# A change to a kernel

A Trainium2 kernel in Tile. Each change is traced through the code before it is run; then its result is given, and at the end why.

## The inputs

From the reference program:

~~~python
D_MODEL = 1024
BATCH = 1
SEQ = 512
DEPTH = 1
CTX_LEN = 256
GRID_W = 64
EPS = 1e-6
N_MOD = 9
D_FF = 2816
M_HEADS = 4
M_HD = 128
M_W = M_HEADS * M_HD
CONV_W = 3
CHUNK = 128
POOL_WINDOWS = (2, 4, 8, 16)
POOL_GROUPS = len(POOL_WINDOWS)
POOL_W = 512
POOL_GW = POOL_W // POOL_GROUPS
MIX_W = M_W + POOL_W
M_COLS = 3 * M_W + 4 * M_HEADS
IN_COLS = M_COLS + POOL_W
kernel_name = 'hybrid_mlstm_pool_macaron_dit'
_drawn_inputs = setup_inputs
def setup_inputs(seed: int = 0) -> dict:
    key = jax.random.key(seed)
    ks = jax.random.split(key, 24)
    nrm = lambda k, shape, s: jax.random.normal(k, shape, jnp.float32) * s
    f_base = jnp.linspace(3.0, 6.0, M_HEADS, dtype=jnp.float32)
    return {
        'x': nrm(ks[0], (BATCH, SEQ, D_MODEL), 1.0),
        'c': nrm(ks[1], (BATCH, D_MODEL), 1.0),
        'ctx': nrm(ks[2], (BATCH, CTX_LEN, D_MODEL), 1.0),
        'c_ctx': nrm(ks[3], (D_MODEL,), 1.0),
        'w_mod': nrm(ks[4], (DEPTH, D_MODEL, N_MOD * D_MODEL), D_MODEL ** -0.5),
        'b_mod': nrm(ks[5], (DEPTH, N_MOD * D_MODEL), 0.02),
        'norm_pre': 1.0 + nrm(ks[6], (DEPTH, 3, D_MODEL), 0.05),
        'norm_post': 1.0 + nrm(ks[7], (DEPTH, 3, D_MODEL), 0.05),
        'ffn_w_in': nrm(ks[8], (DEPTH, 2, D_MODEL, 2 * D_FF), D_MODEL ** -0.5),
        'ffn_w_out': nrm(ks[9], (DEPTH, 2, D_FF, D_MODEL), D_FF ** -0.5),
        'w_in': nrm(ks[10], (DEPTH, D_MODEL, IN_COLS), D_MODEL ** -0.5),
        'w_out': nrm(ks[11], (DEPTH, MIX_W, D_MODEL), MIX_W ** -0.5),
        'conv_w': nrm(ks[12], (DEPTH, CONV_W, M_W), CONV_W ** -0.5),
        'conv_b': nrm(ks[13], (DEPTH, M_W), 0.02),
        'w_q': nrm(ks[14], (DEPTH, M_HEADS, M_HD, M_HD), M_HD ** -0.5),
        'w_k': nrm(ks[15], (DEPTH, M_HEADS, M_HD, M_HD), M_HD ** -0.5),
        'i_bias': nrm(ks[16], (DEPTH, 2, M_HEADS), 0.1),
        'f_bias': f_base + nrm(ks[17], (DEPTH, 2, M_HEADS), 0.1),
        'head_norm': 1.0 + nrm(ks[18], (DEPTH, M_W), 0.05),
        'pool_w': nrm(ks[19], (DEPTH, POOL_GROUPS, POOL_GW, POOL_GW), POOL_GW ** -0.5),
        'pool_scale': 1.0 + nrm(ks[20], (DEPTH, POOL_W), 0.1),
    }
def setup_inputs(seed=0):
    import zlib
    import numpy as np
    out = dict(_drawn_inputs(seed))
    spreads = {}
    factors = {'conv_b': 4.894, 'i_bias': 8.0, 'head_norm': 4.97}
    for name, (base, spread) in spreads.items():
        noise = np.random.default_rng([zlib.crc32(name.encode()), seed]).standard_normal(out[name].shape)
        drawn = base * np.exp(spread * noise) if base else spread * noise
        out[name] = __import__('jax').numpy.asarray(drawn.astype(out[name].dtype))
    for name, factor in factors.items():
        out[name] = (out[name] * factor).astype(out[name].dtype)
    return out
~~~

## The kernel

This version passes the check below. Parts that the changes do not touch are left out, as marked.

~~~python
from contextlib import ExitStack
import concourse.bass as bass
import concourse.tile as tile
from concourse import mybir
from concourse._compat import with_exitstack
from concourse.masks import make_identity
F32 = mybir.dt.float32
F32R = mybir.dt.float32r
BF16 = mybir.dt.bfloat16
AF = mybir.ActivationFunctionType
ALU = mybir.AluOpType
PSUM = bass.MemoryType.PSUM
DRAM = bass.MemoryType.DRAM
P = 128
D = 1024
KD = D // P
DFF = 2816
NF = DFF // P
NCTX = 256
NLAT = 512
NT = NCTX + NLAT
NTT = NT // P
NH = 4
M_W = 512
GCOL = 3 * M_W
PCOL = GCOL + 16
EPS = 1e-6
WINDOWS = (2, 4, 8, 16)
GROWS, GW = 8, 64
HB = 16
@with_exitstack
def tile_layer(ctx: ExitStack, tc: tile.TileContext, x, c, ctxt, c_ctx, w_mod, b_mod, norm_pre, norm_post,
# ... lines 33 to 35 left out
    V, S, G, T = nc.vector, nc.scalar, nc.gpsimd, nc.tensor
    load = nc.sync.dma_start
    dbg = dbg or {}
    const = ctx.enter_context(tc.tile_pool(name="const", bufs=1))
    ypool = ctx.enter_context(tc.tile_pool(name="ypool", bufs=1))
    wpool = ctx.enter_context(tc.tile_pool(name="wpool", bufs=8))
    rpool = ctx.enter_context(tc.tile_pool(name="rpool", bufs=4))
    spool = ctx.enter_context(tc.tile_pool(name="spool", bufs=8))
    dpool = ctx.enter_context(tc.tile_pool(name="dpool", bufs=1, space=DRAM))
    ps_a = ctx.enter_context(tc.tile_pool(name="ps_a", bufs=4, space=PSUM))
    ps_z = ctx.enter_context(tc.tile_pool(name="ps_z", bufs=2, space=PSUM))
    ps_t = ctx.enter_context(tc.tile_pool(name="ps_t", bufs=2, space=PSUM))
    def pa():
        return ps_a.tile([P, 512], F32, tag="a", name="pa")
    def pz():
        return ps_z.tile([P, 512], F32, tag="z", name="pz")
    def pt():
        return ps_t.tile([P, 512], F32, tag="t", name="pt")
    def raw():
        return rpool.tile([P, D], F32, tag="raw", name="raw")
    def small(n=8):
        return spool.tile([P, 8], F32, tag="sm", name="sm")[:, 0:n]
    def sub_to(eng, out_ap, a, b):
        eng.tensor_tensor(out=out_ap, in0=a, in1=b, op=ALU.subtract)
    def split_w(src, pool=wpool, tag="win", lo_eng=V):
        hi = pool.tile([P, D], F32R, tag=tag, name=tag + "h")
        lo = pool.tile([P, D], F32R, tag=tag, name=tag + "l")
        S.copy(hi, src)
        sub_to(lo_eng, lo, src, hi.bitcast(F32))
        return hi, lo
    def mm3(out_ap, wh, wl, xh, xl, first, last):
        T.matmul(out_ap, lhsT=wh, rhs=xh, start=first, stop=False)
        T.matmul(out_ap, lhsT=wl, rhs=xh, start=False, stop=False)
        T.matmul(out_ap, lhsT=wh, rhs=xl, start=False, stop=last)
    def load_cols(w_ap, c0):
        r = raw()
        load(r.rearrange("p (k c) -> p k c", c=P), w_ap[:, c0:c0 + P].rearrange("(k p) c -> p k c", p=P))
        return r
    def kc(t, n=P):
        return t.rearrange("p (k c) -> p k c", c=n)
    ident = const.tile([P, P], F32, name="ident")
    make_identity(nc, ident)
    ones_r = const.tile([P, P], F32R, name="ones_r")
    ones = const.tile([P, P], F32, name="ones")
    V.memset(ones, 1.0)
    V.tensor_copy(ones_r, ones)
    mhalf = const.tile([P, 8], F32, name="mhalf")
    V.memset(mhalf, -0.5)
    sel4 = const.tile([4, 2], F32, name="sel4")
    V.tensor_add(sel4, ident[0:4, 0:2], ident[0:4, 2:4])
    prow = const.tile([64, P], F32, name="prow")
# ... lines 87 to 93 left out
    load(prow[60:64], pool_scale)
    ppc = pt()
    T.transpose(out=ppc[:, 0:64], in_=prow, identity=ident[0:64, 0:64])
    pcol = const.tile([P, 64], F32, name="pcol")
    V.tensor_copy(pcol, ppc[:, 0:64])
    sc = const.tile([P, 16], F32, name="sc")
    S.activation(out=sc, in_=pcol[:, 0:16], func=AF.Silu)
    sc4 = const.tile([P, KD, 4], F32R, name="sc4")
    sc_ks = sc.rearrange("p (s k) -> p k s", k=KD)
    V.tensor_copy(sc4[:, :, 0:2], sc_ks)
    V.tensor_sub(sc4[:, :, 2:4], sc_ks, sc4[:, :, 0:2].bitcast(F32))
    def rstd_of(ssq, n, inv):
        ms = small(n)
        G.tensor_scalar(out=ms, in0=ssq, scalar1=inv, scalar2=EPS, op0=ALU.mult, op1=ALU.add)
        r = small(n)
        G.tensor_tensor(out=r, in0=ms, in1=mhalf[:, 0:n], op=ALU.pow)
        return r
    yh = ypool.tile([P, KD, NT], F32R, name="yh")
    yl = ypool.tile([P, KD, NT], F32R, name="yl")
    rows = {}
    x1_d = [dpool.tile([P, D], F32, name=f"x1_{t}") for t in range(4)]
    x2_d = [dpool.tile([P, D], F32, name=f"x2_{t}") for t in range(4)]
    def bc_row(tl, key):
        load(tl, rows[key].partition_broadcast(P) if len(rows[key].shape) == 1 else rows[key].broadcast_to([P, D]))
        return tl
    def sumsq(src, junk):
        ssq = small(1)
        S.activation(out=junk, in_=src, func=AF.Square, accum_out=ssq)
        return ssq
    def ada_tile(t, z, xr, gc, store, nxt, junk):
        r = rstd_of(sumsq(z, junk), 1, 1.0 / D)
        V.scalar_tensor_tensor(out=z, in0=z, scalar=r, in1=gc, op0=ALU.mult, op1=ALU.mult)
        if nxt is None:
            V.tensor_add(z, z, xr)
            load(store, z)
            return
        V.tensor_add(z, z, xr)
        if store is not None:
            load(store, z)
        a, b = nxt
        r2 = rstd_of(sumsq(z, junk), 1, 1.0 / D)
        V.scalar_tensor_tensor(out=xr, in0=z, scalar=r2, in1=a, op0=ALU.mult, op1=ALU.mult)
        V.tensor_add(xr, xr, b)
        for q in range(2):
            p = pt()
            for j in range(4):
                k = 4 * q + j
                T.transpose(out=p[:, j * P:(j + 1) * P], in_=xr[:, k * P:(k + 1) * P], identity=ident)
            dst = yh[:, 4 * q:4 * q + 4, t * P:(t + 1) * P]
            S.copy(dst, kc(p))
            V.tensor_sub(yl[:, 4 * q:4 * q + 4, t * P:(t + 1) * P], kc(p), dst.bitcast(F32))
    def ffn(wi, wo_ap, blocks_of, tiles, c_lo, c_hi, pool, done, filler):
        ncol = c_hi - c_lo
        z = pool.tile([P, len(tiles), D], F32, tag="z", name="z", bufs=1)
        g = {}
        def in_f(f):
            ah, al = split_w(load_cols(wi, f * P))
            bh, bl = split_w(load_cols(wi, DFF + f * P), lo_eng=V)
            ah, al, bh, bl = kc(ah), kc(al), kc(bh), kc(bl)
            gh = pool.tile([P, ncol], F32R, tag="gh", name="gh", bufs=4)
            gl = pool.tile([P, ncol], F32R, tag="gl", name="gl", bufs=4)
            g[f] = (gh, gl)
            for c0, n in blocks_of(f):
                qa, qb = pa(), pa()
                for q, wh, wl in ((qa, ah, al), (qb, bh, bl)):
                    for k in range(KD):
                        mm3(q[:, 0:n], wh[:, k], wl[:, k], yh[:, k, c0:c0 + n], yl[:, k, c0:c0 + n],
                            k == 0, k == KD - 1)
                s = pool.tile([P, 512], F32, tag="s", name="s", bufs=2)
                S.activation(out=s[:, 0:n], in_=qa[:, 0:n], func=AF.Silu)
                V.tensor_mul(s[:, 0:n], s[:, 0:n], qb[:, 0:n])
                o = c0 - c_lo
                S.copy(gh[:, o:o + n], s[:, 0:n])
                V.tensor_sub(gl[:, o:o + n], s[:, 0:n], gh[:, o:o + n].bitcast(F32))
            filler()
        def out_g(fs, first, last):
            ws = []
            for f in fs:
                r = raw()
                load(r, wo_ap[f * P:(f + 1) * P, :])
                ws.append(split_w(r, pool=pool, tag="wo"))
            for i, t in enumerate(tiles):
                for h in range(2):
                    q = pz()
                    cols = slice(h * 512, (h + 1) * 512)
                    for j, f in enumerate(fs):
                        gh, gl = g[f]
                        wh, wl = ws[j]
                        ts = slice(t * P - c_lo, (t + 1) * P - c_lo)
                        mm3(q, gh[:, ts], gl[:, ts], wh[:, cols], wl[:, cols], j == 0, j == len(fs) - 1)
                    if first:
                        V.tensor_copy(z[:, i, cols], q)
                    else:
                        V.tensor_add(z[:, i, cols], z[:, i, cols], q)
                if last:
                    done(t, z[:, i, :])
        groups = [list(range(2 * i, min(NF, 2 * i + 2))) for i in range((NF + 1) // 2)]
        for f in groups[0]:
            in_f(f)
        for i, gr in enumerate(groups):
            if i + 1 < len(groups):
                for f in groups[i + 1]:
                    in_f(f)
            out_g(gr, i == 0, i == len(groups) - 1)
    with ExitStack() as sx:
        pool = sx.enter_context(tc.tile_pool(name="ffn1", bufs=6))
        def m4(dt=F32):
            return pool.tile([P, D], dt, tag="m4", name="m4")
        junk = pool.tile([P, D], BF16, name="junk", bufs=1)
        if True:
            xnT = pool.tile([P, KD, NT], F32, tag="z", name="xnT", bufs=1)
            for t in range(NTT):
                xt = m4()
                load(xt, ctxt[t * P:(t + 1) * P, :] if t < 2 else x[(t - 2) * P:(t - 1) * P, :])
                r = rstd_of(sumsq(xt, junk), 1, 1.0 / D)
                V.tensor_scalar_mul(xt, xt, r)
                for q in range(2):
                    p = pt()
                    for j in range(4):
                        k = 4 * q + j
                        T.transpose(out=p[:, j * P:(j + 1) * P], in_=xt[:, k * P:(k + 1) * P], identity=ident)
                    dst = xnT[:, 4 * q:4 * q + 4, t * P:(t + 1) * P]
                    if q:
                        V.tensor_copy(dst, kc(p))
                    else:
                        S.copy(dst, kc(p))
            ab = const.tile([P, 2, KD, 2], F32, name="ab")
            for q in range(4):
                pr = pz()
                rowt = spool.tile([4, 512], F32, tag="rowt", name="rowt", bufs=2)
                for ty in range(2):
                    for kh in range(2):
                        r = raw()
                        cs = ty * D + q * 256
                        load(kc(r, 256), w_mod[kh * 512:(kh + 1) * 512, cs:cs + 256].rearrange("(k p) c -> p k c", p=P))
                        wh, wl = split_w(r)
                        for j in range(4):
                            k = kh * 4 + j
                            o = pr[0:4, ty * 256:(ty + 1) * 256]
                            T.matmul(o, lhsT=sc4[:, k], rhs=kc(wh, 256)[:, j], start=(k == 0), stop=False)
                            T.matmul(o, lhsT=sc4[:, k], rhs=kc(wl, 256)[:, j], start=False, stop=(k == KD - 1))
                    V.tensor_copy(rowt[:, ty * 256:(ty + 1) * 256], pr[0:4, ty * 256:(ty + 1) * 256])
                pc = pt()
                for j in range(4):
                    T.matmul(pc[:, 2 * j:2 * j + 2], lhsT=rowt[:, j * P:(j + 1) * P], rhs=sel4, start=True, stop=True)
                pcv = pc[:, 0:8].rearrange("p (t k s) -> p t k s", t=2, k=2)
                ks = slice(2 * q, 2 * q + 2)
                bview = pcol[:, 16:32].rearrange("p (t k) -> p t k", t=2)
                for ty in range(2):
                    V.tensor_tensor(out=ab[:, ty, ks, :], in0=pcv[:, ty],
                                    in1=bview[:, ty, ks].rearrange("p (k o) -> p k o", o=1).broadcast_to([P, 2, 2]),
                                    op=ALU.add)
                V.scalar_tensor_tensor(out=ab[:, 1, ks, :], in0=ab[:, 1, ks, :], scalar=1.0,
                                       in1=pcol[:, 32 + 2 * q:34 + 2 * q].rearrange("p (k o) -> p k o", o=1).broadcast_to([P, 2, 2]),
                                       op0=ALU.add, op1=ALU.mult)
                for k in range(2 * q, 2 * q + 2):
                    for st, c0, n in ((1, 0, NCTX), (0, NCTX, NLAT)):
                        v = xnT[:, k, c0:c0 + n]
                        V.tensor_scalar(out=v, in0=v, scalar1=ab[:, 1, k, st:st + 1], scalar2=ab[:, 0, k, st:st + 1],
                                        op0=ALU.mult, op1=ALU.add)
                    S.copy(yh[:, k], xnT[:, k])
                    sub_to(G if k % 2 else V, yl[:, k], xnT[:, k], yh[:, k].bitcast(F32))
        def mod_steps():
            for blk, streams in ((2, (0, 1)), (3, (0, 1)), (4, (0, 1)), (5, (0,)), (6, (0,)), (7, (0,)), (8, (0,))):
                accs = {}
                for st in streams:
                    accs[st] = m4()
                    G.memset(accs[st], 0.0)
                    load(accs[st][0:1, :], b_mod[blk:blk + 1, :])
                for k in range(KD):
                    w = m4()
                    load(w, w_mod[k * P:(k + 1) * P, blk * D:(blk + 1) * D])
                    for st in streams:
                        V.scalar_tensor_tensor(out=accs[st], in0=w, scalar=sc[:, st * KD + k:st * KD + k + 1],
                                               in1=accs[st], op0=ALU.mult, op1=ALU.add)
                    yield
                j, ty = divmod(blk, 3)
                for st in streams:
                    ah, al = split_w(accs[st])
                    res = m4()
                    if ty:
                        gb = m4()
                        src = norm_pre if ty == 1 else norm_post
                        load(gb, src[j:j + 1, :].broadcast_to([P, D]))
                    for h in range(2):
                        cols = slice(h * 512, (h + 1) * 512)
                        p = pt()
                        T.matmul(p, lhsT=ones_r, rhs=ah[:, cols], start=True, stop=False)
                        T.matmul(p, lhsT=ones_r, rhs=al[:, cols], start=False, stop=True)
                        if ty == 0:
                            S.copy(res[:, cols], p)
                        elif ty == 1:
                            V.scalar_tensor_tensor(out=res[:, cols], in0=p, scalar=1.0, in1=gb[:, cols],
                                                   op0=ALU.add, op1=ALU.mult)
                        else:
                            V.scalar_tensor_tensor(out=res[:, cols], in0=p, scalar=(1.0 if j == 1 else 0.5),
                                                   in1=gb[:, cols], op0=ALU.mult, op1=ALU.mult)
                    row = dpool.tile([1, D], F32, name=f"row{blk}_{st}")
                    rows[(blk, st)] = row
                    load(row, res[0:1, :])
                    yield
        steps = mod_steps()
        def filler():
            for _ in range(4):
                next(steps, None)
        chain = {}
        def done1(t, z):
            if not chain:
                for _ in steps:
                    pass
                for st in (1, 0):
                    for blk in (2, 3, 4):
                        chain[(blk, st)] = bc_row(m4(), (blk, st))
            st = 1 if t < 2 else 0
            xr = raw()
            load(xr, ctxt[t * P:(t + 1) * P, :] if t < 2 else x[(t - 2) * P:(t - 1) * P, :])
            ada_tile(t, z, xr, chain[(2, st)], None if t < 2 else x1_d[t - 2],
                     (chain[(4, st)], chain[(3, st)]), junk)
        ffn(ffn_w_in[0], ffn_w_out[0], lambda f: ((0, 384), (384, 384)), range(NTT), 0, NT, pool, done1, filler)
    if "y1" in dbg:
        load(dbg["y1"], yh.bitcast(F32))
    with ExitStack() as sx:
        pool = sx.enter_context(tc.tile_pool(name="mix", bufs=1))
        def h4(dt=F32):
            return pool.tile([P, D], dt, tag="h4", name="h4", bufs=HB)
        vx = pool.tile([P, NTT, NH, P + 1], F32, name="vx")
# ... lines 320 to 335 left out
        gb = const.tile([P, 1], F32, name="gb")
# ... lines 337 to 342 left out
        wh, wl = split_w(rg)
        wh, wl = kc(wh), kc(wl)
        R = 64
        ir, fr, tr, rst, br, dr, mu = (h4() for _ in range(7))
        for c0, n in ((0, 384), (384, 384)):
# ... lines 348 to 355 left out
        V.scalar_tensor_tensor(out=t_, in0=f_, scalar=-1.0, in1=f_, op0=ALU.mult, op1=ALU.max)
        S.activation(out=t_, in_=t_, func=AF.Exp, scale=-1.0)
        S.activation(out=t_, in_=t_, func=AF.Ln, bias=ones[0:R, 0:1], scale=1.0)
        V.scalar_tensor_tensor(out=f_, in0=f_, scalar=0.0, in1=t_, op0=ALU.min, op1=ALU.subtract)
        def ch(tl, p0=0, p1=R):
            return tl[p0:p1, 0:NT].rearrange("p (c t) -> p c t", t=P)
        V.memset(rst[0:R, 0:NT], 1.0)
# ... lines 363 to 366 left out
        V.tensor_tensor_scan(out=br[lo, 0:NT], data0=rst[lo, 0:NT], data1=fr[lo, 0:NT], initial=0.0,
                             op0=ALU.mult, op1=ALU.add)
        V.tensor_tensor_scan(out=br[hi, 0:NT][:, ::-1], data0=rst[hi, 0:NT][:, ::-1], data1=fr[hi, 0:NT][:, ::-1],
                             initial=0.0, op0=ALU.mult, op1=ALU.add)
# ... lines 371 to 375 left out
        V.tensor_tensor_scan(out=mu[lo, 0:NT], data0=dr[lo, 0:NT], data1=ir[lo, 0:NT], initial=0.0,
                             op0=ALU.add, op1=ALU.max)
        V.tensor_tensor_scan(out=mu[hi, 0:NCTX][:, ::-1], data0=dr[hi, 0:NCTX][:, ::-1], data1=ir[hi, 0:NCTX][:, ::-1],
                             initial=0.0, op0=ALU.add, op1=ALU.max)
        V.tensor_tensor_scan(out=mu[hi, NCTX:NT][:, ::-1], data0=dr[hi, NCTX:NT][:, ::-1],
                             data1=ir[hi, NCTX:NT][:, ::-1], initial=mu[hi, 0:1], op0=ALU.add, op1=ALU.max)
        mc = const.tile([R, 18], F32, name="mc")
# ... lines 383 to 391 left out
        S.activation(out=mc[:, 6:12], in_=mc[:, 6:12], func=AF.Exp)
        V.tensor_sub(ch(tr), ch(ir), mcv[:, 12:18].broadcast_to([R, 6, P]))
        S.activation(out=t_, in_=t_, func=AF.Exp)
        V.tensor_copy(tr[R:2 * R, 0:NT], i_)
        LA = slice(NCTX, NT)
        V.tensor_add(br[0:R, LA], br[0:R, LA], mu[0:R, LA])
        S.activation(out=br[0:R, LA], in_=br[0:R, LA], func=AF.Exp, scale=-1.0)
        negmu = pool.tile([R, 2, NLAT], F32R, name="negmu")
# ... lines 400 to 402 left out
        tcol = pool.tile([P, 6, 2, 2, 4], F32, name="tcol")
# ... lines 404 to 411 left out
        gcol = pool.tile([P, 4, 2, 4], F32, name="gcol")
# ... lines 413 to 418 left out
        sel = pool.tile([R, 8], F32R, name="sel")
        bd = pool.tile([R, 8, 12], F32, name="bd")
# ... lines 421 to 427 left out
        cs_b = pool.tile([P, 8, 12], F32, name="cs_b")
        V.tensor_copy(cs_b.rearrange("p a b -> p (a b)"), p[:, 0:96])
        masks = pool.tile([P, 2, P], F32, name="masks")
        G.memset(masks, 1.0)
        G.affine_select(out=masks[:, 0], in_=masks[:, 0], pattern=[[1, P]], compare_op=ALU.is_ge, fill=0.0, base=0,
                        channel_multiplier=-1)
        G.affine_select(out=masks[:, 1], in_=masks[:, 1], pattern=[[-1, P]], compare_op=ALU.is_ge, fill=0.0, base=0,
                        channel_multiplier=1)
        wqk = pool.tile([P, 2, NH, P], F32, name="wqk")
        load(wqk[:, 0], w_q.rearrange("h d e -> d h e"))
        load(wqk[:, 1], w_k.rearrange("h d e -> d h e"))
        wp = pool.tile([P, NH, P], F32, name="wp")
        load(wp, pool_w.rearrange("g d e -> d g e"))
        mix = {}
        def to_mix(k, src):
            m = h4(F32R)
            S.copy(m[:, 0:512], src)
            V.tensor_sub(m[:, 512:1024], src, m[:, 0:512].bitcast(F32))
            mix[k] = m
        def project(q, wts, c0, n):
            wh, wl = wts
            for k in range(KD):
                mm3(q[:, 0:n], wh[:, k], wl[:, k], yh[:, k, c0:c0 + n], yl[:, k, c0:c0 + n], k == 0, k == KD - 1)
        def cols(c0):
            wh, wl = split_w(load_cols(w_in, c0))
            return kc(wh), kc(wl)
        PW = GW + 16
        def pool_front(g):
# ... lines 456 to 459 left out
            A = h4()[:, 0:GROWS * PW].rearrange("p (r c) -> p r c", c=PW)
# ... lines 461 to 465 left out
            def padd(o, a, b):
                G.tensor_tensor(out=o, in0=a, in1=b, op=ALU.add)
# ... lines 468 to 503 left out
        def pool_back(g, idh):
            q = pz()
            T.matmul(q, lhsT=wp[:, g], rhs=idh[:, 512:1024], start=True, stop=True)
            mf = idh[:, 0:512]
            S.activation(out=mf, in_=q, func=AF.Identity, scale=pcol[:, 60 + g:61 + g])
            to_mix(NH + g, mf)
        DKS = float(P) ** -0.5
        def head_front(h):
# ... lines 512 to 537 left out
            kn = pool.tile([P, 6, P], F32, tag="kn", name="kn", bufs=2)
# ... lines 539 to 553 left out
        def out_gate(h):
            wts = cols(2 * M_W + h * P)
            q = pa()
            project(q, wts, NCTX, NLAT)
            og = pool.tile([P, 512], F32, tag="og", name="og", bufs=2)
            S.activation(out=og, in_=q, func=AF.Tanh, scale=0.5)
            V.tensor_scalar(out=og, in0=og, scalar1=0.5, scalar2=0.5, op0=ALU.mult, op1=ALU.add)
            return og
        def core(h, fr_):
# ... lines 563 to 565 left out
            for d in range(2):
# ... lines 567 to 575 left out
                st = pool.tile([P, 5, P + 1], F32, tag="st", name="st", bufs=2)
# ... lines 577 to 596 left out
                for js, nn in ((range(0, 3), 3), (range(3, 4), 1)):
# ... lines 598 to 611 left out
                    for i, jj in enumerate(js):
# ... lines 613 to 617 left out
                        else:
                            V.scalar_tensor_tensor(out=hs[:, cs], in0=o, scalar=dn[:, jj:jj + 1], in1=hs[:, cs],
                                                   op0=ALU.mult, op1=ALU.add)
            return hm
        def head_back(h, hm, og):
            hs, mf = hm[:, 0:512], hm[:, 512:1024]
            ssq = small(4)
            for j in range(4):
                cs = slice(j * P, (j + 1) * P)
                S.activation(out=mf[:, cs], in_=hs[:, cs], func=AF.Square, accum_out=ssq[:, j:j + 1])
            r = rstd_of(ssq, 4, 1.0 / P)
            V.tensor_tensor(out=kc(hs), in0=kc(hs), in1=r.rearrange("p (c e) -> p c e", e=1).broadcast_to([P, 4, P]),
                            op=ALU.mult)
            q = pz()
            for j in range(4):
                cs = slice(j * P, (j + 1) * P)
                T.transpose(out=q[:, cs], in_=hs[:, cs], identity=ident)
            V.scalar_tensor_tensor(out=mf, in0=q, scalar=pcol[:, 56 + h:57 + h], in1=og, op0=ALU.mult, op1=ALU.mult)
            to_mix(h, mf)
        order_g = (3, 2, 1, 0)
        fr_q = [head_front(0)]
        pd = {order_g[0]: pool_front(order_g[0])}
        for h in range(NH):
            if h + 1 < NH:
                fr_q.append(head_front(h + 1))
            hm = core(h, fr_q.pop(0))
            og = out_gate(h)
# ... lines 645 to 648 left out
        junk = pool.tile([P, D], BF16, tag="kn", name="junk2", bufs=2)
        zt = [h4() for _ in range(4)]
        gc, a2, b2 = (bc_row(h4(), key) for key in ((5, 0), (7, 0), (6, 0)))
        korder = (7, 6, 0, 5, 1, 4, 2, 3)
        for half in range(2):
            cols = slice(half * 512, (half + 1) * 512)
            ws = {}
            for a in range(0, 8, 2):
                r = raw()
                for j in range(2):
                    k = korder[a + j]
                    load(r[:, j * 512:(j + 1) * 512], w_out[k * P:(k + 1) * P, cols])
                wh, wl = split_w(r)
                for j in range(2):
                    ws[korder[a + j]] = (kc(wh, 512)[:, j], kc(wl, 512)[:, j])
            def zmm(q, t, k):
                m = mix[k]
                mm3(q, m[:, t * P:(t + 1) * P], m[:, 512 + t * P:512 + (t + 1) * P], ws[k][0], ws[k][1],
                    k == korder[0], k == korder[-1])
            if half == 0:
                qs = [pa() for _ in range(4)]
                for k in korder:
                    for t in range(4):
                        zmm(qs[t], t, k)
                for t in range(4):
                    V.tensor_copy(zt[t][:, cols], qs[t])
            else:
                for t in range(4):
                    q = pa()
                    for k in korder:
                        zmm(q, t, k)
                    V.tensor_copy(zt[t][:, cols], q)
                    xr = raw()
                    load(xr, x1_d[t])
                    ada_tile(t + 2, zt[t], xr, gc, x2_d[t], (a2, b2), junk)
    with ExitStack() as sx:
        pool = sx.enter_context(tc.tile_pool(name="ffn2", bufs=6))
        junk = pool.tile([P, D], BF16, name="junk3", bufs=1)
        gc2 = pool.tile([P, D], F32, name="gc2", bufs=1)
        bc_row(gc2, (8, 0))
        def done2(t, z):
            xr = raw()
            load(xr, x2_d[t - 2])
            ada_tile(t, z, xr, gc2, out[(t - 2) * P:(t - 1) * P, :], None, junk)
        def blocks2(f):
            return ((NCTX, 256), (NCTX + 256, 256)) if f < 2 else ((NCTX, NLAT),)
        ffn(ffn_w_in[1], ffn_w_out[1], blocks2, range(2, NTT), NCTX, NT, pool, done2, lambda: None)
_INS = ['x', 'c', 'ctx', 'c_ctx', 'w_mod', 'b_mod', 'norm_pre', 'norm_post', 'ffn_w_in', 'ffn_w_out', 'w_in', 'w_out',
        'conv_w', 'conv_b', 'w_q', 'w_k', 'i_bias', 'f_bias', 'head_norm', 'pool_w', 'pool_scale']
_SHAPES = {
    'x': (NLAT, D), 'c': (KD, P), 'ctx': (NCTX, D), 'c_ctx': (KD, P), 'w_mod': (D, 9 * D), 'b_mod': (9, D),
    'norm_pre': (3, D), 'norm_post': (3, D), 'ffn_w_in': (2, D, 2 * DFF), 'ffn_w_out': (2, DFF, D),
    'w_in': (D, PCOL + 512), 'w_out': (D, D), 'conv_w': (12, P), 'conv_b': (4, P), 'w_q': (4, P, P),
    'w_k': (4, P, P), 'i_bias': (2, 4), 'f_bias': (2, 4), 'head_norm': (4, P), 'pool_w': (4, P, P),
    'pool_scale': (4, P),
}
def pool_inverse():
    import numpy as np
    def counts(n, win):
        lo, hi = win // 2, win - 1 - win // 2
        t = np.arange(n)
        return np.minimum(t + hi, n - 1) - np.maximum(t - lo, 0) + 1
    return np.stack([1.0 / np.outer(counts(GROWS, w), counts(GW, w)).reshape(-1) for w in WINDOWS]).astype(np.float32)
def kernel(**inputs):
# ... lines 713 to 719 left out
    def give(name, a):
        arrays[f"in_{name}_dram"] = a
        args.append(nc.dram_tensor(f"in_{name}_dram", a.shape, _mybir.dt.from_np(a.dtype), kind="ExternalInput").ap())
# ... lines 723 to 725 left out
    args.append(nc.dram_tensor("out_0_dram", (1, NLAT, D), F32, kind="ExternalOutput").ap())
# ... lines 727 to 731 left out
~~~

## The check

Each version is built for the chip and then run in the instruction-level simulator with its race detector on. The run must end, and the outputs must be finite and agree with the reference within bounds. A version can fail by a data race, a semaphore race, a deadlock, NaN or inf, wrong values, a read of memory that it has not written, or a refusal by the build. The simulator fills memory that was never written with NaN and refuses most reads of bytes that still belong to an earlier tile. Tile gives a tile its slot at its first write; tiles of one tag take their slots in the order in which the code first writes them, while other ready work may be reordered; a deadlock over slots is found when the kernel is built.

## Change 1, to the kernel above

~~~diff
--- before.py
+++ after.py
@@ -102,157 +102,216 @@
     sc_ks = sc.rearrange("p (s k) -> p k s", k=KD)
     V.tensor_copy(sc4[:, :, 0:2], sc_ks)
     V.tensor_sub(sc4[:, :, 2:4], sc_ks, sc4[:, :, 0:2].bitcast(F32))
-    def rstd_of(ssq, n, inv):
-        ms = small(n)
-        G.tensor_scalar(out=ms, in0=ssq, scalar1=inv, scalar2=EPS, op0=ALU.mult, op1=ALU.add)
+    def power(ms, n):
         r = small(n)
         G.tensor_tensor(out=r, in0=ms, in1=mhalf[:, 0:n], op=ALU.pow)
         return r
+    def square_to(ssq, src, junk):
+        S.activation(out=junk, in_=src, func=AF.Square, scale=D ** -0.5, accum_out=ssq)
+    def rstd1(src, junk):
+        ms = small(1)
+        square_to(ms, src, junk)
+        m2 = small(1)
+        G.tensor_scalar(out=m2, in0=ms, scalar1=EPS, scalar2=None, op0=ALU.add)
+        return power(m2, 1)
+    def rstd2(halves):
+        m2 = small(1)
+        G.tensor_scalar(out=m2, in0=halves[:, 0:1], scalar1=halves[:, 1:2], scalar2=EPS, op0=ALU.add, op1=ALU.add)
+        return power(m2, 1)
     yh = ypool.tile([P, KD, NT], F32R, name="yh")
     yl = ypool.tile([P, KD, NT], F32R, name="yl")
     rows = {}
     x1_d = [dpool.tile([P, D], F32, name=f"x1_{t}") for t in range(4)]
     x2_d = [dpool.tile([P, D], F32, name=f"x2_{t}") for t in range(4)]
-    def bc_row(tl, key):
-        load(tl, rows[key].partition_broadcast(P) if len(rows[key].shape) == 1 else rows[key].broadcast_to([P, D]))
-        return tl
-    def sumsq(src, junk):
-        ssq = small(1)
-        S.activation(out=junk, in_=src, func=AF.Square, accum_out=ssq)
-        return ssq
-    def ada_tile(t, z, xr, gc, store, nxt, junk):
-        r = rstd_of(sumsq(z, junk), 1, 1.0 / D)
+    def ada_tile(t, z, halves, xr, gc, store, nxt, junk):
+        r = rstd2(halves)
+        if nxt is None:
+            for h in range(2):
+                cs = slice(h * 512, (h + 1) * 512)
+                V.scalar_tensor_tensor(out=z[:, cs], in0=z[:, cs], scalar=r, in1=gc[:, cs], op0=ALU.mult, op1=ALU.mult)
+                V.tensor_add(z[:, cs], z[:, cs], xr[:, cs])
+                load(store[:, cs], z[:, cs])
+            return
         V.scalar_tensor_tensor(out=z, in0=z, scalar=r, in1=gc, op0=ALU.mult, op1=ALU.mult)
-        if nxt is None:
-            V.tensor_add(z, z, xr)
-            load(store, z)
-            return
         V.tensor_add(z, z, xr)
         if store is not None:
             load(store, z)
-        a, b = nxt
-        r2 = rstd_of(sumsq(z, junk), 1, 1.0 / D)
-        V.scalar_tensor_tensor(out=xr, in0=z, scalar=r2, in1=a, op0=ALU.mult, op1=ALU.mult)
-        V.tensor_add(xr, xr, b)
+        r2 = rstd1(z, junk)
+        V.tensor_scalar_mul(xr, z, r2)
+        scale, shift = nxt
+        ts = slice(t * P, (t + 1) * P)
+        yf = z if store is None else raw()
         for q in range(2):
             p = pt()
             for j in range(4):
                 k = 4 * q + j
                 T.transpose(out=p[:, j * P:(j + 1) * P], in_=xr[:, k * P:(k + 1) * P], identity=ident)
-            dst = yh[:, 4 * q:4 * q + 4, t * P:(t + 1) * P]
-            S.copy(dst, kc(p))
-            V.tensor_sub(yl[:, 4 * q:4 * q + 4, t * P:(t + 1) * P], kc(p), dst.bitcast(F32))
-    def ffn(wi, wo_ap, blocks_of, tiles, c_lo, c_hi, pool, done, filler):
-        ncol = c_hi - c_lo
-        z = pool.tile([P, len(tiles), D], F32, tag="z", name="z", bufs=1)
-        g = {}
-        def in_f(f):
-            ah, al = split_w(load_cols(wi, f * P))
-            bh, bl = split_w(load_cols(wi, DFF + f * P), lo_eng=V)
-            ah, al, bh, bl = kc(ah), kc(al), kc(bh), kc(bl)
-            gh = pool.tile([P, ncol], F32R, tag="gh", name="gh", bufs=4)
-            gl = pool.tile([P, ncol], F32R, tag="gl", name="gl", bufs=4)
-            g[f] = (gh, gl)
-            for c0, n in blocks_of(f):
-                qa, qb = pa(), pa()
-                for q, wh, wl in ((qa, ah, al), (qb, bh, bl)):
-                    for k in range(KD):
-                        mm3(q[:, 0:n], wh[:, k], wl[:, k], yh[:, k, c0:c0 + n], yl[:, k, c0:c0 + n],
-                            k == 0, k == KD - 1)
-                s = pool.tile([P, 512], F32, tag="s", name="s", bufs=2)
-                S.activation(out=s[:, 0:n], in_=qa[:, 0:n], func=AF.Silu)
-                V.tensor_mul(s[:, 0:n], s[:, 0:n], qb[:, 0:n])
-                o = c0 - c_lo
-                S.copy(gh[:, o:o + n], s[:, 0:n])
-                V.tensor_sub(gl[:, o:o + n], s[:, 0:n], gh[:, o:o + n].bitcast(F32))
-            filler()
-        def out_g(fs, first, last):
+            for j in range(4):
+                k = 4 * q + j
+                S.activation(out=yf[:, k * P:(k + 1) * P], in_=p[:, j * P:(j + 1) * P], func=AF.Identity,
+                             scale=scale[:, k:k + 1], bias=shift[:, k:k + 1])
+            ks = slice(4 * q, 4 * q + 4)
+            ysrc = kc(yf[:, q * 512:(q + 1) * 512])
+            S.copy(yh[:, ks, ts], ysrc)
+            V.tensor_sub(yl[:, ks, ts], ysrc, yh[:, ks, ts].bitcast(F32))
+    def bc_row(tl, key):
+        load(tl, rows[key].broadcast_to([P, D]))
+        return tl
+    def columns(name, keys):
+        n = len(keys)
+        crow = spool.tile([32, P], F32, tag="crow", name="crow", bufs=1)
+        for i, key in enumerate(keys):
+            load(crow[8 * i:8 * i + 8, :], rows[key].rearrange("o (k p) -> (o k) p", p=P))
+        p = pt()
+        T.transpose(out=p[:, 0:8 * n], in_=crow[0:8 * n, :], identity=ident[0:8 * n, 0:8 * n])
+        ccol = const.tile([P, 32], F32, tag=name, name=name)
+        V.tensor_copy(ccol[:, 0:8 * n], p[:, 0:8 * n])
+        return [ccol[:, 8 * i:8 * i + 8] for i in range(n)]
+    class Ffn:
+        def __init__(self, wi, wo_ap, tiles, c_lo, c_hi, pool, done, filler, junk):
+            self.wi, self.wo_ap, self.tiles, self.c_lo, self.pool = wi, wo_ap, tiles, c_lo, pool
+            self.done, self.filler, self.junk = done, filler, junk
+            self.ncol = c_hi - c_lo
+            self.g, self.w = {}, {}
+        def weights(self, f):
+            ah, al = split_w(load_cols(self.wi, f * P))
+            bh, bl = split_w(load_cols(self.wi, DFF + f * P))
+            self.w[f] = ((kc(ah), kc(al)), (kc(bh), kc(bl)))
+            self.g[f] = tuple(self.pool.tile([P, self.ncol], F32R, tag=n, name=n, bufs=4) for n in ("gh", "gl"))
+        def accumulate(self, f, c0, n, qs, ks):
+            for k in ks:
+                for q, (wh, wl) in zip(qs, self.w[f]):
+                    mm3(q[:, 0:n], wh[:, k], wl[:, k], yh[:, k, c0:c0 + n], yl[:, k, c0:c0 + n], k == 0, k == KD - 1)
+        def gate(self, f, c0, n, qs):
+            qa, qb = qs
+            gh, gl = self.g[f]
+            s = self.pool.tile([P, 512], F32, tag="s", name="s", bufs=2)
+            S.activation(out=s[:, 0:n], in_=qa[:, 0:n], func=AF.Silu)
+            V.tensor_mul(s[:, 0:n], s[:, 0:n], qb[:, 0:n])
+            o = c0 - self.c_lo
+            S.copy(gh[:, o:o + n], s[:, 0:n])
+            V.tensor_sub(gl[:, o:o + n], s[:, 0:n], gh[:, o:o + n].bitcast(F32))
+        def block(self, f, c0, n):
+            qs = (pa(), pa())
+            for i in range(2):
+                wh, wl = self.w[f][i]
+                for k in range(KD):
+                    mm3(qs[i][:, 0:n], wh[:, k], wl[:, k], yh[:, k, c0:c0 + n], yl[:, k, c0:c0 + n],
+                        k == 0, k == KD - 1)
+            self.gate(f, c0, n, qs)
+        def in_f(self, f, blocks):
+            self.weights(f)
+            for c0, n in blocks:
+                self.block(f, c0, n)
+            self.filler()
+        def out_g(self, fs, first, last):
             ws = []
             for f in fs:
                 r = raw()
-                load(r, wo_ap[f * P:(f + 1) * P, :])
-                ws.append(split_w(r, pool=pool, tag="wo"))
-            for i, t in enumerate(tiles):
+                load(r, self.wo_ap[f * P:(f + 1) * P, :])
+                ws.append(split_w(r, pool=self.pool, tag="wo"))
+            z = self.z
+            for i, t in enumerate(self.tiles):
+                halves = small(2)
                 for h in range(2):
                     q = pz()
                     cols = slice(h * 512, (h + 1) * 512)
                     for j, f in enumerate(fs):
-                        gh, gl = g[f]
+                        gh, gl = self.g[f]
                         wh, wl = ws[j]
-                        ts = slice(t * P - c_lo, (t + 1) * P - c_lo)
+                        ts = slice(t * P - self.c_lo, (t + 1) * P - self.c_lo)
                         mm3(q, gh[:, ts], gl[:, ts], wh[:, cols], wl[:, cols], j == 0, j == len(fs) - 1)
                     if first:
                         V.tensor_copy(z[:, i, cols], q)
                     else:
                         V.tensor_add(z[:, i, cols], z[:, i, cols], q)
+                    if last:
+                        square_to(halves[:, h:h + 1], z[:, i, cols], self.junk[:, cols])
                 if last:
-                    done(t, z[:, i, :])
-        groups = [list(range(2 * i, min(NF, 2 * i + 2))) for i in range((NF + 1) // 2)]
-        for f in groups[0]:
-            in_f(f)
-        for i, gr in enumerate(groups):
-            if i + 1 < len(groups):
-                for f in groups[i + 1]:
-                    in_f(f)
-            out_g(gr, i == 0, i == len(groups) - 1)
+                    self.done(t, z[:, i, :], halves)
+        def run(self, blocks_of, started=()):
+            groups = [list(range(2 * i, min(NF, 2 * i + 2))) for i in range((NF + 1) // 2)]
+            for i, gr in enumerate(groups):
+                for f in gr:
+                    if f not in started:
+                        self.in_f(f, blocks_of(f))
+                if i == 0:
+                    self.z = self.pool.tile([P, len(self.tiles), D], F32, tag="z", name="z", bufs=1)
+                else:
+                    self.out_g(groups[i - 1], i == 1, False)
+            self.out_g(groups[-1], False, True)
     with ExitStack() as sx:
         pool = sx.enter_context(tc.tile_pool(name="ffn1", bufs=6))
         def m4(dt=F32):
             return pool.tile([P, D], dt, tag="m4", name="m4")
         junk = pool.tile([P, D], BF16, name="junk", bufs=1)
-        if True:
-            xnT = pool.tile([P, KD, NT], F32, tag="z", name="xnT", bufs=1)
-            for t in range(NTT):
-                xt = m4()
-                load(xt, ctxt[t * P:(t + 1) * P, :] if t < 2 else x[(t - 2) * P:(t - 1) * P, :])
-                r = rstd_of(sumsq(xt, junk), 1, 1.0 / D)
-                V.tensor_scalar_mul(xt, xt, r)
-                for q in range(2):
-                    p = pt()
+        chain = {}
+        def done1(t, z, halves):
+            if not chain:
+                begin_chain()
+            st = 1 if t < 2 else 0
+            xr = raw()
+            load(xr, ctxt[t * P:(t + 1) * P, :] if t < 2 else x[(t - 2) * P:(t - 1) * P, :])
+            ada_tile(t, z, halves, xr, chain["g"][st], None if t < 2 else x1_d[t - 2], chain["y"][st], junk)
+        blocks1 = ((0, 384), (384, 384))
+        f1 = Ffn(ffn_w_in[0], ffn_w_out[0], range(NTT), 0, NT, pool, done1, lambda: filler(), junk)
+        xnT = pool.tile([P, KD, NT], F32, tag="z", name="xnT", bufs=1)
+        for t in range(NTT):
+            xt = m4()
+            load(xt, ctxt[t * P:(t + 1) * P, :] if t < 2 else x[(t - 2) * P:(t - 1) * P, :])
+            r = rstd1(xt, junk)
+            V.tensor_scalar_mul(xt, xt, r)
+            for q in range(2):
+                p = pt()
+                for j in range(4):
+                    k = 4 * q + j
+                    T.transpose(out=p[:, j * P:(j + 1) * P], in_=xt[:, k * P:(k + 1) * P], identity=ident)
+                S.copy(xnT[:, 4 * q:4 * q + 4, t * P:(t + 1) * P], kc(p))
+        ab = const.tile([P, 2, KD, 2], F32, name="ab")
+        early = [(0, blocks1[0], (pa(), pa())), (0, blocks1[1], (pa(), pa())), (1, blocks1[0], (pz(), pz()))]
+        for q in range(4):
+            pr = pt()
+            rowt = spool.tile([4, 512], F32, tag="rowt", name="rowt", bufs=2)
+            for ty in range(2):
+                for kh in range(2):
+                    r = raw()
+                    cs = ty * D + q * 256
+                    load(kc(r, 256), w_mod[kh * 512:(kh + 1) * 512, cs:cs + 256].rearrange("(k p) c -> p k c", p=P))
+                    wh, wl = split_w(r)
                     for j in range(4):
-                        k = 4 * q + j
-                        T.transpose(out=p[:, j * P:(j + 1) * P], in_=xt[:, k * P:(k + 1) * P], identity=ident)
-                    dst = xnT[:, 4 * q:4 * q + 4, t * P:(t + 1) * P]
-                    if q:
-                        V.tensor_copy(dst, kc(p))
-                    else:
-                        S.copy(dst, kc(p))
-            ab = const.tile([P, 2, KD, 2], F32, name="ab")
-            for q in range(4):
-                pr = pz()
-                rowt = spool.tile([4, 512], F32, tag="rowt", name="rowt", bufs=2)
-                for ty in range(2):
-                    for kh in range(2):
-                        r = raw()
-                        cs = ty * D + q * 256
-                        load(kc(r, 256), w_mod[kh * 512:(kh + 1) * 512, cs:cs + 256].rearrange("(k p) c -> p k c", p=P))
-                        wh, wl = split_w(r)
-                        for j in range(4):
-                            k = kh * 4 + j
-                            o = pr[0:4, ty * 256:(ty + 1) * 256]
-                            T.matmul(o, lhsT=sc4[:, k], rhs=kc(wh, 256)[:, j], start=(k == 0), stop=False)
-                            T.matmul(o, lhsT=sc4[:, k], rhs=kc(wl, 256)[:, j], start=False, stop=(k == KD - 1))
-                    V.tensor_copy(rowt[:, ty * 256:(ty + 1) * 256], pr[0:4, ty * 256:(ty + 1) * 256])
-                pc = pt()
-                for j in range(4):
-                    T.matmul(pc[:, 2 * j:2 * j + 2], lhsT=rowt[:, j * P:(j + 1) * P], rhs=sel4, start=True, stop=True)
-                pcv = pc[:, 0:8].rearrange("p (t k s) -> p t k s", t=2, k=2)
-                ks = slice(2 * q, 2 * q + 2)
-                bview = pcol[:, 16:32].rearrange("p (t k) -> p t k", t=2)
-                for ty in range(2):
-                    V.tensor_tensor(out=ab[:, ty, ks, :], in0=pcv[:, ty],
-                                    in1=bview[:, ty, ks].rearrange("p (k o) -> p k o", o=1).broadcast_to([P, 2, 2]),
-                                    op=ALU.add)
-                V.scalar_tensor_tensor(out=ab[:, 1, ks, :], in0=ab[:, 1, ks, :], scalar=1.0,
-                                       in1=pcol[:, 32 + 2 * q:34 + 2 * q].rearrange("p (k o) -> p k o", o=1).broadcast_to([P, 2, 2]),
-                                       op0=ALU.add, op1=ALU.mult)
-                for k in range(2 * q, 2 * q + 2):
-                    for st, c0, n in ((1, 0, NCTX), (0, NCTX, NLAT)):
-                        v = xnT[:, k, c0:c0 + n]
-                        V.tensor_scalar(out=v, in0=v, scalar1=ab[:, 1, k, st:st + 1], scalar2=ab[:, 0, k, st:st + 1],
-                                        op0=ALU.mult, op1=ALU.add)
-                    S.copy(yh[:, k], xnT[:, k])
-                    sub_to(G if k % 2 else V, yl[:, k], xnT[:, k], yh[:, k].bitcast(F32))
+                        k = kh * 4 + j
+                        o = pr[0:4, ty * 256:(ty + 1) * 256]
+                        T.matmul(o, lhsT=sc4[:, k], rhs=kc(wh, 256)[:, j], start=(k == 0), stop=False)
+                        T.matmul(o, lhsT=sc4[:, k], rhs=kc(wl, 256)[:, j], start=False, stop=(k == KD - 1))
+                S.copy(rowt[:, ty * 256:(ty + 1) * 256], pr[0:4, ty * 256:(ty + 1) * 256])
+            pc = pt()
+            for j in range(4):
+                T.matmul(pc[:, 2 * j:2 * j + 2], lhsT=rowt[:, j * P:(j + 1) * P], rhs=sel4, start=True, stop=True)
+            pcv = pc[:, 0:8].rearrange("p (t k s) -> p t k s", t=2, k=2)
+            ks = slice(2 * q, 2 * q + 2)
+            bview = pcol[:, 16:32].rearrange("p (t k) -> p t k", t=2)
+            for ty in range(2):
+                V.tensor_tensor(out=ab[:, ty, ks, :], in0=pcv[:, ty],
+                                in1=bview[:, ty, ks].rearrange("p (k o) -> p k o", o=1).broadcast_to([P, 2, 2]),
+                                op=ALU.add)
+            V.scalar_tensor_tensor(out=ab[:, 1, ks, :], in0=ab[:, 1, ks, :], scalar=1.0,
+                                   in1=pcol[:, 32 + 2 * q:34 + 2 * q].rearrange("p (k o) -> p k o", o=1).broadcast_to([P, 2, 2]),
+                                   op0=ALU.add, op1=ALU.mult)
+            for k in range(2 * q, 2 * q + 2):
+                for st, c0, n in ((1, 0, NCTX), (0, NCTX, NLAT)):
+                    v = xnT[:, k, c0:c0 + n]
+                    V.tensor_scalar(out=v, in0=v, scalar1=ab[:, 1, k, st:st + 1], scalar2=ab[:, 0, k, st:st + 1],
+                                    op0=ALU.mult, op1=ALU.add)
+                S.copy(yh[:, k], xnT[:, k])
+                sub_to(V, yl[:, k], xnT[:, k], yh[:, k].bitcast(F32))
+            if q < 2:
+                f1.weights(q)
+            for f, (c0, n), qs in early:
+                if q >= f:
+                    f1.accumulate(f, c0, n, qs, range(0, 2 * q + 2) if q == f else range(2 * q, 2 * q + 2))
+        for f, (c0, n), qs in early:
+            f1.gate(f, c0, n, qs)
+        f1.block(1, *blocks1[1])
         def mod_steps():
             for blk, streams in ((2, (0, 1)), (3, (0, 1)), (4, (0, 1)), (5, (0,)), (6, (0,)), (7, (0,)), (8, (0,))):
                 accs = {}
@@ -296,20 +355,13 @@
         def filler():
             for _ in range(4):
                 next(steps, None)
-        chain = {}
-        def done1(t, z):
-            if not chain:
-                for _ in steps:
-                    pass
-                for st in (1, 0):
-                    for blk in (2, 3, 4):
-                        chain[(blk, st)] = bc_row(m4(), (blk, st))
-            st = 1 if t < 2 else 0
-            xr = raw()
-            load(xr, ctxt[t * P:(t + 1) * P, :] if t < 2 else x[(t - 2) * P:(t - 1) * P, :])
-            ada_tile(t, z, xr, chain[(2, st)], None if t < 2 else x1_d[t - 2],
-                     (chain[(4, st)], chain[(3, st)]), junk)
-        ffn(ffn_w_in[0], ffn_w_out[0], lambda f: ((0, 384), (384, 384)), range(NTT), 0, NT, pool, done1, filler)
+        def begin_chain():
+            for _ in steps:
+                pass
+            chain["g"] = [bc_row(m4(), (2, st)) for st in range(2)]
+            cols = columns("ycol1", [(4, 0), (3, 0), (4, 1), (3, 1)])
+            chain["y"] = [(cols[0], cols[1]), (cols[2], cols[3])]
+        f1.run(lambda f: blocks1, started=(0, 1))
     if "y1" in dbg:
         load(dbg["y1"], yh.bitcast(F32))
     with ExitStack() as sx:
@@ -625,7 +677,9 @@
             for j in range(4):
                 cs = slice(j * P, (j + 1) * P)
                 S.activation(out=mf[:, cs], in_=hs[:, cs], func=AF.Square, accum_out=ssq[:, j:j + 1])
-            r = rstd_of(ssq, 4, 1.0 / P)
+            ms = small(4)
+            G.tensor_scalar(out=ms, in0=ssq, scalar1=1.0 / P, scalar2=EPS, op0=ALU.mult, op1=ALU.add)
+            r = power(ms, 4)
             V.tensor_tensor(out=kc(hs), in0=kc(hs), in1=r.rearrange("p (c e) -> p c e", e=1).broadcast_to([P, 4, P]),
                             op=ALU.mult)
             q = pz()
@@ -648,7 +702,9 @@
             pool_back(order_g[h], pd.pop(order_g[h]))
         junk = pool.tile([P, D], BF16, tag="kn", name="junk2", bufs=2)
         zt = [h4() for _ in range(4)]
-        gc, a2, b2 = (bc_row(h4(), key) for key in ((5, 0), (7, 0), (6, 0)))
+        gc = bc_row(h4(), (5, 0))
+        ycol2 = columns("ycol2", [(7, 0), (6, 0)])
+        halves = [small(2) for _ in range(4)]
         korder = (7, 6, 0, 5, 1, 4, 2, 3)
         for half in range(2):
             cols = slice(half * 512, (half + 1) * 512)
@@ -672,27 +728,28 @@
                         zmm(qs[t], t, k)
                 for t in range(4):
                     V.tensor_copy(zt[t][:, cols], qs[t])
+                    square_to(halves[t][:, 0:1], zt[t][:, cols], junk[:, cols])
             else:
                 for t in range(4):
                     q = pa()
                     for k in korder:
                         zmm(q, t, k)
                     V.tensor_copy(zt[t][:, cols], q)
+                    square_to(halves[t][:, 1:2], zt[t][:, cols], junk[:, cols])
                     xr = raw()
                     load(xr, x1_d[t])
-                    ada_tile(t + 2, zt[t], xr, gc, x2_d[t], (a2, b2), junk)
+                    ada_tile(t + 2, zt[t], halves[t], xr, gc, x2_d[t], ycol2, junk)
     with ExitStack() as sx:
         pool = sx.enter_context(tc.tile_pool(name="ffn2", bufs=6))
         junk = pool.tile([P, D], BF16, name="junk3", bufs=1)
         gc2 = pool.tile([P, D], F32, name="gc2", bufs=1)
         bc_row(gc2, (8, 0))
-        def done2(t, z):
+        def done2(t, z, halves):
             xr = raw()
             load(xr, x2_d[t - 2])
-            ada_tile(t, z, xr, gc2, out[(t - 2) * P:(t - 1) * P, :], None, junk)
-        def blocks2(f):
-            return ((NCTX, 256), (NCTX + 256, 256)) if f < 2 else ((NCTX, NLAT),)
-        ffn(ffn_w_in[1], ffn_w_out[1], blocks2, range(2, NTT), NCTX, NT, pool, done2, lambda: None)
+            ada_tile(t, z, halves, xr, gc2, out[(t - 2) * P:(t - 1) * P, :], None, junk)
+        f2 = Ffn(ffn_w_in[1], ffn_w_out[1], range(2, NTT), NCTX, NT, pool, done2, lambda: None, junk)
+        f2.run(lambda f: ((NCTX, 256), (NCTX + 256, 256)) if f < 2 else ((NCTX, NLAT),))
 _INS = ['x', 'c', 'ctx', 'c_ctx', 'w_mod', 'b_mod', 'norm_pre', 'norm_post', 'ffn_w_in', 'ffn_w_out', 'w_in', 'w_out',
         'conv_w', 'conv_b', 'w_q', 'w_k', 'i_bias', 'f_bias', 'head_norm', 'pool_w', 'pool_scale']
 _SHAPES = {
~~~

### Trace

1. Hunks in order.
 - Helpers: `rstd_of` and `sumsq` become `power`, `square_to`, `rstd1`, `rstd2` (tag `sm`, 8 slots; the scale is folded into the Square). `ada_tile` takes `halves`, applies scale and shift per column after the transpose, and uses a `raw()` tile `yf` when a store exists.
 - New `columns`: tag `crow` in spool with bufs=1, plus const tiles `ycol1` and `ycol2`.
 - `ffn` becomes class `Ffn`, with tags `gh`, `gl`, `s`, `wo`, `z`, and `win` through `split_w`.
 - Prologue: `pr` moves from `pz()` to `pt()`. `early` holds four `pa` and two `pz` tiles. `f1.weights(q)` and `f1.accumulate` run inside the `for q in range(4)` loop.
 - `begin_chain`, the head_back rstd, the mix tail with four `halves`, and ffn2 with `Ffn`.

2. Helpers. `rstd1` squares with scale D^-0.5, so the accumulator output is sum(x²)/1024; EPS is added, then the pow. `rstd2` adds two such half sums and EPS. The arithmetic equals the old mean plus EPS. The scalar `halves[:, 1:2]` is an SBUF [P, 1] operand at the same start partition, and GpSimd touches no PSUM here. `halves` columns 0 and 1 are written by `square_to(halves[:, h:h + 1], ...)` before `done`. Values hold.

3. `ada_tile`. Is xr·scale + shift after the transpose the same as before? Column k of `scale` holds rows[(4, st)][k·128 + p] on partition p, since `crow` row 8i+k is the k-th 128-run and the transpose moves it to column 8i+k. `columns` receives (4,0),(3,0),(4,1),(3,1), and `chain["y"][st]` picks the (4, st), (3, st) pair. That matches the old a and b. With `store is None`, `yf` is `z`, whose last other reader is `V.tensor_scalar_mul(xr, z, r2)`; that read comes earlier, and the overwrite goes through tracked tiles. The indices are right.

4. PSUM during the prologue. `early` fills tag `a` (4 of 4) and tag `z` (2 of 2). The loop itself needs only `pr` and `pc`, both from `pt` (2 slots). `pr` dies at its `S.copy` into `rowt`, and `pc` at the adds into `ab`. Trip q=1 can reuse both slots. Nothing else asks for `a` or `z` until the gates have run, after which `f1.block(1, *blocks1[1])` takes two `a` slots. There are eight banks in all, each early group alone in its own bank. The PSUM side has no cycle.

5. Accumulation ranges. f=0: q=0 gives k 0,1; q=1 gives 2,3; q=2 gives 4,5; q=3 gives 6,7. f=1: at q=1 range(0,4), then 4,5, then 6,7. `start` falls on k == 0 and `stop` on k == 7, once per tile. The `yh[:, k]` and `yl[:, k]` slices for 2q and 2q+1 are written just before in the same trip. Every needed k is covered exactly once.

6. SBUF slots of tag `win`. `split_w` makes two tiles, both with `tag=tag`, i.e. "win", in `wpool`, which is declared `bufs=8`. The diff leaves both lines alone. Do the weights now held across the loop leave room for the w_mod splits?
 - q=0: four `split_w(r)` calls for (ty, kh) take 8 tiles in turn, each released after its matmuls into `pr`. Then `f1.weights(0)` writes ah, al, bh, bl: 4 slots. Each is read by `accumulate` at k 0,1 and again at q=1, 2, 3, so its release follows the k=7 matmuls of trip q=3.
 - q=1: four splits again, 8 tiles, through the 4 remaining slots. They drain, since their readers are the `pr` matmuls, whose only other needs are `sc4` and a `t` slot. Then `f1.weights(1)` takes the other 4. These too are read at k=6,7 in trip q=3, and again by `block(1, ...)` after the loop.
 - Held now: 4 + 4 = 8 of 8.
 - q=2: the first `wh, wl = split_w(r)` for ty=0, kh=0 needs a `win` slot for `hi`. No slot is free.

7. Can any of the eight be released without that split? The release of f=0's ah needs its matmul with `yh[:, 6]` and `yh[:, 7]`, from trip q=3. `S.copy(yh[:, k], xnT[:, k])` for k=6,7 follows the `V.tensor_scalar` that scales xnT by `ab[:, 1, k, ...]`. That `ab` slice comes from `pcv`, from `rowt`, from `pr` of q=3, whose matmuls read the `wh`, `wl` of q=3. Those tiles are written after the q=2 tiles of the same tag. Already k=4,5 needs the q=2 tiles themselves. So the q=2 split waits for a slot, the slot waits for matmuls on yh 6,7, and those wait for the q=2 and q=3 splits. A closed cycle.

8. Could the scheduler get out by reordering? Tiles of one tag are first written in code order, so `weights(1)`, called at q=1, cannot be written after q=2's splits. Other ready work does not free a `win` slot, because every holder still has the q=3 readers. The earlier form had no such hold: `in_f` ran after the whole prologue. The cycle is present on every schedule.

9. Remaining places, briefly. Tag `z` in ffn1: `xnT` is read last at q=3's yh and yl, and `self.z` is first written in `out_g`, later. Slots `gh` and `gl`: group i+1 is written before `out_g(i)`, 4 tiles each, enough. In the mix tail four `halves` stay in `sm` while each `ada_tile` uses short-lived ones; 8 slots suffice. `lambda: filler()` resolves its name only in `run`, after the definition. Space grows by one 512-byte `crow` and two 128-byte const tiles; the total is not formed here. core, head_front, kernel and pool_front are partly left out and do not bear on the prologue.

10. Weighing. The values, PSUM use and indices hold. The `win` slots do not: eight are pinned at the end of trip q=1, and trip q=2 needs another before any can be freed. This is independent of timing and would be met while the kernel is built, as a deadlock over slots. The forecast is a deadlock.

Verdict before the run: it deadlocks (chance of passing: 3 in 100).

### Result

The version deadlocked.

~~~text
DeadlockException: Deadlock detected!
Tile pa_751 (needed by I-753, InstMatmult from kernel.py::67) is waiting for a slot of tag 'a' of pool 'ps_a' (bufs=4); all of that tag's slots are held by pa_254, pa_255, pa_256, pa_257.
Tile winh_516 (needed by I-518, InstTensorCopy from kernel.py::63) is waiting for a slot of tag 'win' of pool 'wpool' (bufs=8); all of that tag's slots are held by winh_338, winh_344, winh_452, winh_458, winl_339, winl_345, winl_453, winl_459.
Tile raw_626 (needed by I-627, InstDMACopy from kernel.py::279) is waiting for a slot of tag 'raw' (without tag= or offset=, a tile's tag is its name) of pool 'rpool' (bufs=4); all of that tag's slots are held by raw_514, raw_528, raw_543, raw_557.
If the tiles on a line above must be live at the same time, raise bufs= for their tag or give some of them another tag.
  line 784, in kernel: with _tile.TileContext(nc) as tc:
~~~

## Trying a fix

Steps 6 and 7 find it: `winh_516` is the q=2 split, and the eight named holders of tag `win` (bufs=8) are the tiles of `f1.weights(0)` and `f1.weights(1)`. `raw_626` and `pa_751` wait behind it. Four must go elsewhere; tag `wo` of `ffn1`, with six slots, is idle then.

~~~diff
--- before.py
+++ after.py
@@ -174,7 +174,7 @@
             self.ncol = c_hi - c_lo
             self.g, self.w = {}, {}
-        def weights(self, f):
-            ah, al = split_w(load_cols(self.wi, f * P))
-            bh, bl = split_w(load_cols(self.wi, DFF + f * P))
+        def weights(self, f, **kw):
+            ah, al = split_w(load_cols(self.wi, f * P), **kw)
+            bh, bl = split_w(load_cols(self.wi, DFF + f * P), **kw)
             self.w[f] = ((kc(ah), kc(al)), (kc(bh), kc(bl)))
             self.g[f] = tuple(self.pool.tile([P, self.ncol], F32R, tag=n, name=n, bufs=4) for n in ("gh", "gl"))
@@ -306,5 +306,5 @@
                 sub_to(V, yl[:, k], xnT[:, k], yh[:, k].bitcast(F32))
             if q < 2:
-                f1.weights(q)
+                f1.weights(q, **(dict(pool=pool, tag="wo") if q == 0 else {}))
             for f, (c0, n), qs in early:
                 if q >= f:
~~~

Only the four tiles of `f1.weights(1)` now stay in `win`, so the w_mod splits pass through the other four slots. The four of `f1.weights(0)` take 4 of 6 `wo` slots and are last read at q=3, before `out_g` needs that tag. Shape and dtype match, so no space is added. The remaining risk is a fault in the later code that the deadlock hid, in `columns`, the `sm` slots or the space total; it looks small. Chance of passing: 87 in 100.

The patched version passed the check.

The run confirms that the build finds no deadlock and that the outputs pass; the patched version was not run on a chip. The patch cures the fault and keeps every early accumulation. It takes up `wo` slots: two of six remain free until the q=3 matmuls. "Four must go elsewhere" is too strong: a split needs two slots, so two fewer holders would open the cycle. No printed line shows another place to mend.

## Why change 1 failed

The deciding rule is stated with the check: tiles of one tag are first written in code order. If `win` tiles held across trips have last readers that depend on a later `win` split, they must therefore leave that split the two slots it needs; here they left none. Before the change, `in_f` took its weight tiles after the whole prologue, so each w_mod split was released by its own matmuls into `pr`.

On a chip. The build stops while the instructions are being ordered, so no program exists and nothing reaches a chip.

The trace in hindsight. The forecast was right. Steps 6 and 7 decided it, and the message agrees with them. Step 4's account of tag `a` stands beside the message: `f1.block(1, *blocks1[1])` waits only because the gates come after the blocked loop. Step 8's claim that reordering gives no way out rests on the dependences of step 7; the build, which tried its own order, agrees with it. The left-out lines were not needed. Step 9's mix-tail and space remarks were closed without a full sum, but the patched version keeps those lines and passed.

To carry over. When work that holds weight tiles is moved into a loop that still splits other weights under the same tag, count the tiles held across trips, together with those that one split needs, against `bufs`, and ask whether their last reader depends on a later split of that tag.
